# A change to a kernel

A Trainium2 kernel in Tile. Each change is traced through the code before it is run; then its result is given, and at the end why.

## The inputs

From the reference program:

~~~python
D_MODEL = 1024
BATCH = 1
SEQ = 256
DEPTH = 2
GRID_W = 64
CTX_LEN = 256
N_MIXERS = 4
Q_BLOCK = 128
ROPE_BASE = 10000.0
EPS = 1e-6
ADA_CHUNKS = 6
RET_HEADS = 4
RET_DK = D_MODEL // RET_HEADS
RET_DV = 2 * RET_DK
RET_CHUNK = 128
DIFF_HEADS = 8
DIFF_DH = D_MODEL // (2 * DIFF_HEADS)
DIFF_DV = 2 * DIFF_DH
NA_HEADS = 16
NA_DH = D_MODEL // NA_HEADS
NA_WIN_H = 8
NA_WIN_W = 16
MLA_HEADS = 16
MLA_Q_RANK = 256
MLA_KV_RANK = 128
MLA_NOPE = 64
MLA_ROPE = 32
MLA_V = 64
MLA_QK = MLA_NOPE + MLA_ROPE
FFN_HIDDEN = -(-8 * D_MODEL // (3 * 256)) * 256
HEAD_DIM = 64
ROT_DIM = HEAD_DIM // 4
ROPE_THETA = 500000.0
A_Q_HEADS = 8
A_KV_HEADS = 2
A_WINDOW = 128
B_GROUPS = ((128, 1), (512, 4), (2048, 16))
N_B_GROUPS = 3
B_HEADS_PER_GROUP = 4
D_FF = 4 * D_MODEL
PLE_DIM = 256
N_BRANCHES = 2
LN_EPS = 1e-5
DEEPNORM_ALPHA = (2 * DEPTH) ** 0.25
DEEPNORM_BETA = (8 * DEPTH) ** -0.25
A_Q_W = A_Q_HEADS * HEAD_DIM
A_KV_W = A_KV_HEADS * HEAD_DIM
B_W = B_HEADS * HEAD_DIM
def setup_inputs(seed=0):
    out = dict(first_inputs(seed))
    for name, value in second_inputs(seed + 1).items():
        if name != "x":
            out[name + "_2"] = value
    return out
def setup_inputs(seed=0):
    import zlib
    import numpy as np
    out = dict(_drawn_inputs(seed))
    spreads = {}
    factors = {'ret_norm_g': 8.0,
     'diff_q_norm_g': 8.0,
     'diff_k_norm_g': 8.0,
     'diff_lambda': 8.0,
     'diff_subln_g': 28.014,
     'b_gate_2': 8.0,
     'a_sink_2': 59.026,
     'w_branch_a_2': 3.319,
     'w_branch_b_2': 4.367,
     'b_ple_gate_2': 5.841}
    for name, (base, spread) in spreads.items():
        noise = np.random.default_rng([zlib.crc32(name.encode()), seed]).standard_normal(out[name].shape)
        drawn = base * np.exp(spread * noise) if base else spread * noise
        out[name] = __import__('jax').numpy.asarray(drawn.astype(out[name].dtype))
    for name, factor in factors.items():
        out[name] = (out[name] * factor).astype(out[name].dtype)
    return out
~~~

## The kernel

This version passes the check below. Parts that the changes do not touch are left out, as marked.

~~~python
import math
from contextlib import ExitStack
import concourse.bass as bass
import concourse.tile as tile
from concourse import bass_isa, mybir
from concourse._compat import with_exitstack
F32 = mybir.dt.float32
F32R = mybir.dt.float32r
BF16 = mybir.dt.bfloat16
AF = mybir.ActivationFunctionType
OP = mybir.AluOpType
AX = mybir.AxisListType
# ... lines 13 to 16 left out
ALPHA = 4.0 ** 0.25
# ... lines 18 to 24 left out
def tile_blocks(ctx: ExitStack, tc: tile.TileContext, a, out, stop=None):
# ... lines 26 to 39 left out
    def t2(dt=F32):
        return tp.tile([128, 512], dt, tag="t2", name="t2", bufs=4)
# ... lines 42 to 56 left out
        pe.matmul(ps, lh, rl, start=start, stop=False)
        pe.matmul(ps, lh, rh, start=False, stop=False)
        pe.matmul(ps, ll, rh, start=False, stop=stop)
    mhalf = st.tile([128, 8], F32, name="mhalf")
    pool.memset(mhalf, -0.5)
    act.activation(tiny(8), mhalf, AF.Tanh)
# ... lines 63 to 93 left out
    def rsqrt(src, n, scale, eps):
        v = tiny(8)[:, :n]
        dve.tensor_scalar(v, src, scale, eps, op0=OP.mult, op1=OP.add)
# ... lines 97 to 99 left out
    def split(src, hi, lo):
        return act.activation(hi, src, AF.Copy), dve.tensor_sub(lo, src, f(hi))
    def raw_units(src, kc, n):
        step = 1024 // n
        for k0 in range(0, kc, step):
            kk = min(step, kc - k0)
            r = wp.tile([128, 1024], F32, tag="raw", name="raw", bufs=3)[:, :kk * n]
            piece = src[:, k0:k0 + kk]
# ... lines 108 to 113 left out
            yield k0, kk, r
# ... lines 115 to 117 left out
    def step(after=None):
# ... lines 119 to 144 left out
    def units(src, kc, n):
        for k0, kk, r in raw_units(src, kc, n):
# ... lines 147 to 152 left out
            yield k0, kk, hv, lv
    def rows_view(w):
        return w.rearrange("(k p) n -> p k n", p=128)
    def proj_tok(src, kc, tiles, n=512, t_outer=0):
        ps = [acc(cols=n) for _ in tiles]
        held = []
        for k0, kk, h, l in units(src, kc, n):
            held.append((k0, kk, h, l))
            if k0 + kk < kc and k0 + kk > kc - t_outer:
                continue
            for p, (x, t0) in zip(ps, tiles):
                for j0, jj, hh, ll in held:
                    for k in range(jj):
                        kg_ = j0 + k
                        mm3(p, x.hi(kg_, t0, t0 + 128), x.lo(kg_, t0, t0 + 128), hh[:, k], ll[:, k],
                            kg_ == 0, kg_ == kc - 1)
            held = []
            yield None
        yield ps
    def run(g):
        r = None
        for r in g:
            pass
        return r
    def proj_feat(src, kc, n, x, t0, t1):
        ps = [acc(cols=t1 - t0) for _ in range(n // 128)]
        for k0, kk, h, l in units(src, kc, n):
            for i, p in enumerate(ps):
                for k in range(kk):
                    kg_ = k0 + k
                    w = slice(i * 128, (i + 1) * 128)
# ... lines 184 to 186 left out
    def rms_rows(xt):
        junk = t2().bitcast(BF16)
# ... lines 189 to 192 left out
        dve.tensor_scalar(ss[:, 2:3], ss[:, 0:1], 1.0 / D, RMS_EPS, op0=OP.mult, op1=OP.add)
        dve.scalar_tensor_tensor(ss[:, 2:3], ss[:, 1:2], 1.0 / D, ss[:, 2:3], op0=OP.mult, op1=OP.add)
# ... lines 195 to 198 left out
        act.activation(xn[1], xt[:, 512:1024], AF.Copy, scale=r)
# ... lines 200 to 207 left out
    def ln_rows(xt):
        mean, r = ln_stats(xt)
        nb = tiny(1)
        dve.scalar_tensor_tensor(nb, mean, -1.0, r, op0=OP.mult, op1=OP.mult)
        x0, x1 = xt[:, 0:512], xt[:, 512:1024]
        act.activation(x1, x1, AF.Identity, scale=r, bias=nb)
# ... lines 214 to 216 left out
        ps = tr()
# ... lines 218 to 222 left out
    def affine(src, c, hi, lo, sc, sh):
        v = t2().rearrange("p (c t) -> p c t", c=2)
        act.activation(v[:, 0], src[:, 0], AF.Identity, scale=sc(c), bias=sh(c))
        dve.tensor_scalar(v[:, 1], src[:, 1], sc(c + 1), sh(c + 1), op0=OP.mult, op1=OP.add)
        split(v, hi, lo)
    def feat_tile(xn, t, x, sc=None, sh=None):
        for k in (0, 4):
# ... lines 230 to 233 left out
            if sc:
                src, v = v, t2().rearrange("p (c t) -> p c t", c=4)
                for i in range(4):
                    if i % 2:
                        dve.tensor_scalar(v[:, i], src[:, i], sc(k + i), sh(k + i), op0=OP.mult, op1=OP.add)
                    else:
                        act.activation(v[:, i], src[:, i], AF.Identity, scale=sc(k + i), bias=sh(k + i))
            last = split(v, x.quad(k, t * 128, True), x.quad(k, t * 128, False))
        return last
    def proj_last(src, kc, tiles, epi, feat, lag=-6):
        ps = [[acc(), acc()] for _ in tiles] if len(tiles) == 2 else None
        assert ps or kc == 4
        def cols(k0, k1, n):
            return units(src[:, k0:k1, n * 512:(n + 1) * 512], k1 - k0, 512)
        for u in range(0, kc - 4, 2):
            for n in range(2):
                for _, kk, h, l in cols(u, u + 2, n):
                    for p, (x, t0) in zip(ps, tiles):
# ... lines 252 to 257 left out
        for t, (x, t0) in enumerate(tiles):
# ... lines 259 to 264 left out
            if t:
                last = feat(t - 1) if t < 3 else (feat(t - 1), last)[1]
            epi(t, p)
        if len(tiles) == 4:
# ... lines 269 to 276 left out
    def split_scaled(src, col, hi, lo):
        act.activation(hi, src, AF.Copy, scale=col)
        dve.scalar_tensor_tensor(lo, src, col, f(hi), op0=OP.mult, op1=OP.subtract)
# ... lines 280 to 290 left out
    act.activation(tc_, cT, AF.Tanh, scale=0.5)
    sT = st.tile([128, 16], F32, name="sT")
    dve.scalar_tensor_tensor(sT, tc_, 1.0, cT, op0=OP.add, op1=OP.mult)
# ... lines 294 to 306 left out
    def ada_first(q, w):
        for c in range(2):
# ... lines 309 to 314 left out
            s = t2()[0:2, 0:256]
            act.activation(s, ps, AF.Copy)
# ... lines 317 to 319 left out
            dve.scalar_tensor_tensor(mods[0][:, c, q * 2:q * 2 + 2], pt, float(c),
                                     adab[:, 0, c, q * 2:q * 2 + 2].unsqueeze(2).to_broadcast([128, 2, 2]),
                                     op0=OP.add, op1=OP.add)
    def ada_cols(l, c, n, streams, gates=None, scratch=None):
        ac = [tp.tile([128, 512], F32, tag="ad", name="ad", bufs=2) for _ in streams]
        lo, cs = c * D + n * 512, slice(n * 512, (n + 1) * 512)
# ... lines 326 to 328 left out
        for k in range(8):
            r = wp.tile([128, 512], F32, tag="rb", name="rb", bufs=2)
            nc.sync.dma_start(r, a["ada_w"][l, k * 128:(k + 1) * 128, lo:lo + 512])
            for s in streams:
# ... lines 333 to 335 left out
                else:
                    dve.scalar_tensor_tensor(ac[s], r, w, ac[s], op0=OP.mult, op1=OP.add)
            if k < 7:
                yield
        for s in streams:
            for h in range(2):
                cs = slice(n * 512 + h * 256, n * 512 + h * 256 + 256)
                rt = tp.tile([128, 256], F32, tag="ar", name="ar", bufs=1)
                pool.partition_all_reduce(rt, ac[s][:, h * 256:h * 256 + 256], 128, bass_isa.ReduceOp.add)
# ... lines 345 to 348 left out
                else:
# ... lines 350 to 352 left out
                    dve.tensor_reduce(m, rv, AX.X, OP.add)
                    j = n * 4 + h * 2
                    dve.scalar_tensor_tensor(mods[l][:, c, j:j + 2, s], m, 1.0 if c in (1, 4) else 0.0,
                                             adab[:, l, c, j:j + 2], op0=OP.add, op1=OP.add)
        yield
    def mod_fns(l, c, s):
        return (lambda k: mods[l][:, c + 1, k, s:s + 1]), (lambda k: mods[l][:, c, k, s:s + 1])
    def modulator(l, c, xs, acts):
        norm = {}
        def epi(t):
            norm[t] = rms_rows(xs[t])
        def feat(t):
            x, col, s = acts(t)
            return feat_tile(norm[t], col, x, *mod_fns(l, c, s))
        return epi, feat
    def gated(xt, ps, gate, n):
        cs = slice(n * 512, (n + 1) * 512)
        t = t2()
# ... lines 371 to 383 left out
    for s, xt in enumerate((x_lat, x_ctx)):
        xn = [rms_rows(t) for t in xt]
        v = slot(f"A{s}", F32).rearrange("p (c t) -> p c t", t=256)
        for k in range(0, 8, 2):
# ... lines 388 to 390 left out
            else:
                act.activation(v[:, k:k + 2], ps, AF.Copy)
# ... lines 393 to 398 left out
    dve.tensor_scalar(lg_d, lg_e, 2.0, None, op0=OP.add)
# ... lines 400 to 406 left out
    for n in (17, 15, 13, 11, 9, 7, 5, 3, 1):
        dve.tensor_tensor(lg_p, lg_p, lg_q, op=OP.mult)
        dve.tensor_scalar(lg_p, lg_p, 1.0 / n, None, op0=OP.add)
# ... lines 410 to 412 left out
    dve.scalar_tensor_tensor(log_gamma, lg_p, -2.0, log_gamma, op0=OP.mult, op1=OP.add)
# ... lines 414 to 429 left out
    def ret_decay(h):
# ... lines 431 to 433 left out
        u, v = t2(), t2()
        act.activation(u, cb1, AF.Exp, scale=lf, bias=lg256[:, h:h + 1])
        act.activation(v, cb1, AF.Exp, scale=lg_neg[:, 4 + h:5 + h], bias=lg256[:, 4 + h:5 + h])
        dve.tensor_tensor(dt[:, :, 0:256], v2(u), v2(v), op=OP.add)
        u, v = t2(), t2()
# ... lines 439 to 446 left out
    def ret_qk(g, qk, qkl):
        ps = run(g)
        for t in range(4):
            if t < 2:
                s, v = t2(), t2()
# ... lines 452 to 460 left out
            else:
                s = t2()
                act.activation(s, ps[t], AF.Copy)
            tk = slice(t * 128, (t + 1) * 128)
            to_feat(s, qk[:, :, tk], qkl[:, :, tk])
    def ret_in(h, g=None):
        qk, qkl = slot("A0"), slot("A1")
        qkv, qklv = [t.rearrange("p (c t) -> p c t", t=512) for t in (qk, qkl)]
        ret_qk(g or proj_tok(ret_qk_src(h), 8, tok4), qkv, qklv)
        vh, vl = [slot(t).rearrange("p (t d) -> p t d", t=4) for t in ("A2", "A3")]
        ps = run(proj_tok(wr[:, :, 2048 + h * 512:2560 + h * 512], 8, tok4))
# ... lines 472 to 474 left out
    def ret_scores(qk, qkl, dt):
        loc = slot("P4").rearrange("p (l j i) -> p l j i", l=2, j=2)
        cro = slot("P8").rearrange("p (l j i) -> p l j i", l=2, j=2)
        for c in range(2):
            for j in range(2):
# ... lines 480 to 482 left out
                kt = slice(c * 256 + j * 128, c * 256 + j * 128 + 128)
# ... lines 484 to 489 left out
    def ret_gate(h):
        sg = slot("A6", F32).rearrange("p (c t) -> p c t", c=4)
        ps = proj_feat(wr[:, :, 4096 + h * 512:4608 + h * 512], 8, 512, h0, 0, 512)
        for c in range(4):
            th = t2()
            act.activation(th, ps[c], AF.Tanh, scale=0.5)
            dve.scalar_tensor_tensor(th, th, 1.0, ps[c], op0=OP.add, op1=OP.mult)
            act.activation(sg[:, c], th, AF.Copy, scale=ret_gh[:, h * 4 + c:h * 4 + c + 1])
        return sg
    def ret_av(loc, cro, vh, vl, sg, place):
        z, zl = [slot(p) for p in place]
        zv, zlv = [t.rearrange("p (c t) -> p c t", c=4) for t in (z, zl)]
        def post(t, ps):
# ... lines 503 to 508 left out
            nb = tiny(1)
            dve.scalar_tensor_tensor(nb, mv[:, 0:1], -1.0, r, op0=OP.mult, op1=OP.mult)
            act.activation(on, ps, AF.Identity, scale=r, bias=nb)
# ... lines 512 to 514 left out
            tk = slice(t * 128, (t + 1) * 128)
# ... lines 516 to 532 left out
    def ret_out(h, z, gates):
        xs = x_lat + x_ctx
        for n in range(2):
            src = wro[:, h * 4:h * 4 + 4, n * 512:(n + 1) * 512]
            ps = run(proj_tok(src, 4, [(z, t * 128) for t in range(4)]))
            for t in range(4):
                gated(xs[t], ps[t], gates[t // 2], n)
    first = proj_tok(ret_qk_src(0), 8, tok4)
# ... lines 541 to 571 left out
    epi, feat = modulator(0, 3, x_all, lambda t: (h1, t, t // 2))
    def gated_all(xs, gates, epi):
        def f_(t, ps):
            for n in range(2):
                gated(xs[t], ps[n], gates[t // 2], n)
            epi(t)
        return f_
    proj_last(wro[:, 12:16], 4, [(pend, t * 128) for t in range(4)], gated_all(x_all, gates, epi), feat)
    feat(3)
    def done(name, xs):
        if stop != name:
            return False
        for t, x in enumerate(xs):
# ... lines 585 to 588 left out
    lamv = t2()[:, 0:256]
    pool.dma_start(lamv, a["lam"].partition_broadcast(128))
    ropeD = t2()[:, 0:256]
    pool.dma_start(ropeD, a["diff_cst"])
    ropeD_c, ropeD_s = [ropeD[:, i * 128:(i + 1) * 128].rearrange("p (t d) -> p t d", t=2) for i in range(2)]
    prod = t2()[:, 0:128].rearrange("p (a d) -> p a d", a=2)
# ... lines 595 to 597 left out
    dve.tensor_reduce(lsum, prod, AX.X, OP.add)
# ... lines 599 to 602 left out
    dve.tensor_scalar(nlam, nlam, -LAMBDA_INIT, None, op0=OP.add)
    sub_gain = st.tile([128, 1], F32, name="sub_gain")
    dve.tensor_scalar(sub_gain, sub_col, 1.0 - LAMBDA_INIT, None, op0=OP.mult)
    def gain_tables(g, scale, tabs):
        gs = t2()[:, 0:64]
        dve.tensor_scalar(gs, g, scale, None, op0=OP.mult)
# ... lines 609 to 619 left out
    def swiglu(l, x, ntok, cols, places, xs, gates, first_split, ends):
# ... lines 621 to 623 left out
        for part, (c0, c1) in enumerate(cols):
            hid = [None] * (c1 - c0)
            for c in range(c0, c1, 2):
# ... lines 627 to 636 left out
                for p, q in spans:
                    ps = [[acc(cols=q - p) for _ in range(2)] for _ in range(2)]
                    for g in range(2):
                        for k0, kk, h, lo in held[g]:
                            for s in range(2):
                                w = slice(s * 128, s * 128 + 128)
# ... lines 643 to 645 left out
                    for s in range(2):
                        i = (c - c0) % per + s
                        u = t2()[:, 0:q - p]
                        act.activation(u, ps[0][s], AF.Tanh, scale=0.5)
                        dve.scalar_tensor_tensor(u, u, 1.0, ps[0][s], op0=OP.add, op1=OP.mult)
# ... lines 651 to 654 left out
            tiles = [(hx, t * 128) for t in range(nt)]
            last = part == len(cols) - 1
            if not last or nt > 2:
                c1_ = c1 - 4 if last else c1
                for n in range(2):
                    ps = run(proj_tok(w2[:, c0:c1_, n * 512:(n + 1) * 512], c1_ - c0, tiles))
                    for t in range(nt):
                        gated(xs[t], ps[t], gates[t // 2], n)
            if last:
                if nt > 2:
                    k_ = c1 - c0 - 4
                    hx = Act(lambda k, p, q, hx=hx: hx.hi(k + k_, p, q), lambda k, p, q, hx=hx: hx.lo(k + k_, p, q))
                    tiles, c0 = [(hx, t * 128) for t in range(nt)], c1 - 4
                epi, feat = ends()
                proj_last(w2[:, c0:c1], c1 - c0, tiles, gated_all(xs, gates, epi), feat, -14)
                return feat
    gates = [slot("G0", F32), slot("G1", F32)]
    scratch = dr.tile([1, D], F32, name="gate_row")
    background("gate", 1, [ada_cols(0, 5, n, (0, 1), gates) for n in range(2)])
    background("mods", 1.6, [ada_cols(1, c, n, (0, 1)) for c in (0, 1) for n in range(2)])
    background("mods", 2.2, [ada_cols(1, 2, n, (0,), scratch=scratch) for n in range(2)])
    background("mods2", 2.2, [ada_cols(1, c, n, (0,)) for c in (3, 4) for n in range(2)])
    hl1, hc1 = [None] * 2
    def l1_in():
        nonlocal hl1, hc1
        require("mods")
        hl1, hc1 = act256(slot("H0"), slot("H1")), act256(slot("H2"), slot("H3"))
        return modulator(1, 0, x_all, lambda t: ((hl1, hc1)[t // 2], t % 2, t // 2))
    feat = swiglu(0, h1, 512, [(0, 12), (12, 22)], [("A0", "A1"), ("A2", "A3"), ("A4", "A5")], x_all, gates, 1, l1_in)
    if done("L0", x_all):
        return
    feat(3)
    wd = rows_view(a["diff_w_in"][0])
    tok2 = [(hl1, 0), (hl1, 128)]
    tokd = tok2 + [(hc1, 0), (hc1, 128)]
    def head_norm(ps, tab, t):
        u, v = t2(), t2()
        g3 = lambda x: x.rearrange("p (h d) -> p h d", h=8)
        act.activation(u, ps, AF.Square)
        ss = tiny(8)
        dve.tensor_reduce(ss, g3(u), AX.X, OP.add)
        r = rsqrt(ss, 8, 1.0 / 64, RMS_EPS)
        dve.tensor_tensor(g3(v), g3(ps), r.unsqueeze(2).to_broadcast([128, 8, 64]), op=OP.mult)
        if t is None:
            return v
        w = t2()
        v5, w5 = [x.rearrange("p (h r q d) -> p h r q d", h=8, r=2, q=2) for x in (v, w)]
        s5 = tab[:, 1, t].rearrange("p (r q d) -> p r q d", r=2, q=2)
        for q in range(2):
            for r in range(2):
                dve.tensor_tensor(w5[:, :, r, q], v5[:, :, r, 1 - q],
                                  s5[:, r, q].unsqueeze(1).to_broadcast([128, 8, 16]), op=OP.mult)
        dve.tensor_tensor(g3(u), g3(v), tab[:, 0, t].unsqueeze(1).to_broadcast([128, 8, 64]), op=OP.mult)
        dve.tensor_add(u, u, w)
        return u
    qh, ql = [slot(t).rearrange("p (h t) -> p h t", h=8) for t in ("A0", "A1")]
    def proj_pairs(src, groups):
        held = []
        for tiles in groups:
            ps = [acc() for _ in tiles]
            for i in range(4):
                if len(held) == i:
                    held.append(next(ws) if i else next(ws := units(src, 8, 512)))
                k0, kk, h, l = held[i]
                for p, (x, t0) in zip(ps, tiles):
                    for k in range(k0, k0 + kk):
# ... lines 721 to 726 stand in the diff
            yield
        for t in range(2):
            tk = slice(t * 128, (t + 1) * 128)
            to_feat(head_norm(ps[t], qtab, t), qh[:, n * 4:n * 4 + 4, tk], ql[:, n * 4:n * 4 + 4, tk], ps[t])
    def diff_k(n, places):
        kv[n, 0] = [slot(t).rearrange("p (h t) -> p h t", h=4) for t in places]
        ctx = 0
        for ps in proj_pairs(wd[:, :, 1024 + n * 512:1536 + n * 512], lat_ctx):
            if ps:
                for t in range(2):
                    tk = slice(ctx * 256 + t * 128, ctx * 256 + t * 128 + 128)
                    s = head_norm(ps[t], ktab, None if ctx else t)
                    to_feat(s, kv[n, 0][0][:, :, tk], kv[n, 0][1][:, :, tk], ps[t], kg_col if ctx else None)
                ctx = 1
            yield
    def diff_v(n, places):
        vh, vl = [slot(t).rearrange("p (t d) -> p t d", t=4) for t in places]
        ctx = 0
        for ps in proj_pairs(wd[:, :, 2048 + n * 512:2560 + n * 512], lat_ctx):
            if ps:
                for t in range(2):
                    split(ps[t], vh[:, ctx * 2 + t], vl[:, ctx * 2 + t])
                ctx = 1
            yield
        kv[n, 1] = [vh, vl]
    kv = {}
    sums = st.tile([128, 2, 16], F32, name="sums")
    def diff_attend():
        exps, pts, ons = {}, {}, {}
        def col(m, j, t):
            i = (j // 2) * 4 + t * 2 + j % 2
            return sums[:, m, i:i + 1]
        def score(j, t):
            kh, kl = kv[j // 4, 0]
            tk = slice(t * 128, t * 128 + 128)
            exps[j, t] = []
            for m in range(2):
                ps = sc()
                pr = slice(m * 64, m * 64 + 64)
                mm3(ps, qh[pr, j, tk], ql[pr, j, tk], kh[pr, j % 4], kl[pr, j % 4], True, True)
                nm = tiny(1)
                dve.tensor_reduce(nm, ps, AX.X, OP.max, negate=True)
                ex = ta()
                act.activation(ex, ps, AF.Exp, bias=nm, accum_out=col(m, j, t))
                exps[j, t].append(ex)
        def combine(j, t):
            if t == 0:
                pts[j] = [slot(g)[:, 0:1024].rearrange("p (c t) -> p c t", c=4) for g in (("P4", "C0"), ("X2", "X3"))[j % 2]]
            e0, e1 = exps.pop((j, t))
            w = tiny(2)
            dve.reciprocal(w[:, 0:1], col(1, j, t))
            dve.scalar_tensor_tensor(w[:, 1:2], col(0, j, t), nlam, w[:, 0:1], op0=OP.mult, op1=OP.mult)
            dve.scalar_tensor_tensor(e0, e1, w[:, 1:2], e0, op0=OP.mult, op1=OP.add)
            to_feat(e0, *[p[:, :, t * 128:t * 128 + 128] for p in pts[j]])
        def values(j):
            vh, vl = kv[j // 4, 1]
            pt = pts.pop(j)
            ps = tr(cols=256)
            dv = slice((j % 4) * 128, (j % 4) * 128 + 128)
            for c in range(4):
                mm3(ps, vh[:, c, dv], vl[:, c, dv], pt[0][:, c], pt[1][:, c], c == 0, c == 3)
            if j % 2 == 0:
                ons[0] = wp.tile([128, 512], F32, tag="rb", name="rb", bufs=2)
            act.activation(ons[0][:, (j % 2) * 256:(j % 2) * 256 + 256], ps, AF.Copy)
        def pair(p):
# ... lines 792 to 801 left out
            dve.tensor_reduce(sq, g4(u), AX.X, OP.add)
# ... lines 803 to 813 left out
        for u in range(20):
# ... lines 815 to 827 left out
            yield
    def weave(main, other, every=1):
        r, i = None, 0
        for r in main:
            i += 1
            if i % every == 0:
                next(other, None)
        return r
    def alongside(main, other, before):
        for i, _ in enumerate(main, 1):
            for _ in range(before.count(i)):
                next(other, None)
    o_ = []
    od = Act(lambda k, p, q: o_[k // 2][0][:, k % 2, p:q], lambda k, p, q: o_[k // 2][1][:, k % 2, p:q])
    wdo = rows_view(a["diff_w_out"][0])
    def diff_out():
        ps = [[acc() for _ in range(2)] for _ in range(2)]
        held = []
        for p in range(4):
            for n in range(2):
                for k0, kk, h, l in units(wdo[:, p * 2:p * 2 + 2, n * 512:(n + 1) * 512], 2, 512):
                    held.append((n, p * 2, kk, h, l))
                if p < 3:
                    for t in range(2):
                        out_mm(ps, t, held)
                    held = []
                    yield
        for t in range(2):
            out_mm(ps, t, held)
            if t:
                feat(0)
            epi(t, ps[t])
        yield
    def out_mm(ps, t, held):
        tk = (t * 128, t * 128 + 128)
        for n, k0, kk, h, l in held:
            for k in range(kk):
                mm3(ps[t][n], od.hi(k0 + k, *tk), od.lo(k0 + k, *tk), h[:, k], l[:, k], k0 + k == 0, k0 + k == 7)
    streams = {"q": diff_q(0), "Q": diff_q(1), "k": diff_k(0, ("A2", "A3")), "v": diff_v(0, ("A4", "A5")),
               "K": diff_k(1, ("A6", "P8")), "V": diff_v(1, ("A2", "A3")), "a": diff_attend(), "o": diff_out()}
    def emit(order):
        for c in order:
            next(streams[c], None)
    emit('qqqqqqvvvvvvvvvvvkkkkkkkkkk')
    gates = [slot("G0", F32)]
    act.dma_start(gates[0], scratch[0].partition_broadcast(128))
    for n in range(2):
        ns = slice(n * 512, (n + 1) * 512)
        b = t2()
        act.dma_start(b, a["ada_b"][1, 2 * D + n * 512:2 * D + n * 512 + 512].partition_broadcast(128))
        dve.tensor_add(gates[0][:, ns], gates[0][:, ns], b)
    emit('QQaQQaQQKaKKaKKaKKaKKaKaVVaVVVaVVVaVVVa')
    require("mods2")
    epi, feat = modulator(1, 3, x_lat, lambda t: (h2, t, 0))
    epi = gated_all(x_lat, gates, epi)
    h2 = act256(slot("H0"), slot("H1"))
    emit('oaoaoaoaoaoaaaoo')
    feat(1)
    if done("diff", x_lat):
        return
    gates = [slot("G0", F32)]
    background("gate", 0.5, [ada_cols(1, 5, n, (0,), gates) for n in range(2)])
    hm = None
    def l2_in():
        nonlocal hm
# ... lines 893 to 899 stand in the diff
    pool.dma_start(m0, a["masks"][:, 0:1024])
    pool.dma_start(m1, a["masks"][:, 1024:1536])
    mask_a = m0[:, 0:512].rearrange("p (t k) -> p t k", t=2)
    mask_b = [m0[:, 512:1024].rearrange("p (t k) -> p t k", t=2),
              m1[:, 0:256].unsqueeze(1).to_broadcast([128, 2, 256]),
              m1[:, 256:512].unsqueeze(1).to_broadcast([128, 2, 256])]
    gbh = st.tile([128, 2, 16], F32, name="gbh")
    dve.tensor_scalar(gbh, gate_b, 0.5, None, op0=OP.mult)
    xs = x_lat
    def gain(l, i):
        g, b = slot("X2", F32), slot("X3", F32)
        names = (("ln1_g_2", "ln1_b_2"), ("ln2_g_2", "ln2_b_2"))[i // 2]
        pool.dma_start(g, a[names[0]][l].partition_broadcast(128))
        pool.dma_start(b, a[names[1]][l].partition_broadcast(128))
        return g, b
    def post_norm(l, i, late=-150):
        g, b = gain(l, i)
        with tc.high_priority(offset=late):
            for t in range(2):
                dve.tensor_tensor(xs[t], xs[t], g, op=OP.mult)
                dve.tensor_add(xs[t], xs[t], b)
    for l in range(2):
        wi = rows_view(a["w_in_2"][l])
        tokm = [(hm, 0), (hm, 128)]
        qka = [slot(t)[:, 0:1536].rearrange("p (h t) -> p h t", t=256) for t in ("A0", "A1")]
        qb = [slot(t)[:, 0:1536].rearrange("p (h t) -> p h t", t=256) for t in ("A2", "A3")]
        kb = [slot(t)[:, 0:1536].rearrange("p (h t) -> p h t", t=256) for t in ("A4", "A5")]
        va_t = [slot("G1"), slot("D4")]
        vb_t = [slot("P8"), slot("A6"), slot("P4")]
        for t in va_t + vb_t:
            pool.memset(f(t), 0.0)
        def va(kt, hl, kvh, odd):
            o = hl * 320 + kvh * 128 + (0 if odd else 64)
            return va_t[kt][:, o:o + 128]
        def vb_place(pair, arr):
            if pair < 4:
                return vb_t[pair // 2], arr * 384 + (pair % 2) * 192
            if pair == 4:
                return vb_t[2], arr * 192
            return vb_t[arr // 2], 1536 + (arr % 2) * 192
        def vb(kt, hl, head):
            t, o = vb_place(head // 2, kt * 2 + hl)
            o += (head % 2) * 64
            return t[:, o:o + 128]
        def rope(s, c0, nh, t):
            x = s[:, c0:c0 + nh * 64].rearrange("p (h d) -> p h d", d=64)
            uv = tp.tile([128, 512], F32, tag="ad", name="ad", bufs=2)[:, 0:256]
            u, v = [uv[:, i * 128:i * 128 + nh * 16].rearrange("p (h d) -> p h d", d=16) for i in range(2)]
            dve.tensor_tensor(u, x[:, :, 0:16], rope2_c[:, t].unsqueeze(1).to_broadcast([128, nh, 16]), op=OP.mult)
            for q in range(2):
                dve.tensor_tensor(v[:, :, q * 8:q * 8 + 8], x[:, :, 8 - q * 8:16 - q * 8],
                                   rope2_s[:, t, q * 8:q * 8 + 8].unsqueeze(1).to_broadcast([128, nh, 8]), op=OP.mult)
            dve.tensor_add(x[:, :, 0:16], u, v)
        def pairs_to_feat(srcs, npairs, dst, p0):
            for p in range(0, npairs, 2):
                m = min(2, npairs - p)
                ps = tr(cols=m * 256)
                for i in range(m):
                    for t in range(2):
                        pe.transpose(ps[:, i * 256 + t * 128:i * 256 + t * 128 + 128],
                                     srcs[t][:, (p + i) * 128:(p + i + 1) * 128], ident)
                split(ps.rearrange("p (c t) -> p c t", c=m), dst[0][:, p0 + p:p0 + p + m], dst[1][:, p0 + p:p0 + p + m])
        def v_split(ps, views):
# ... lines 963 to 969 stand in the diff
                if nb == 1:
                    s3 = ps[t][:, 128:256].rearrange("p (g d) -> p g d", g=2)
                    o3 = [va_t[t][:, hl * 320 + 64:hl * 320 + 320].rearrange("p (g z) -> p g z", g=2)[:, :, 0:64] for hl in range(2)]
                    split(s3, *o3)
                if nb >= 4:
                    h0_ = 0 if nb == 4 else 4
                    for pr in (0, 2) if nb == 4 else (2, 4, 5):
                        if nb == 4 and pr:
                            continue
                        npr = 1 if pr >= 4 else 2
                        c0 = (256 if nb == 4 else 0) + (pr * 2 - h0_) * 64
                        s4 = ps[t][:, c0:c0 + npr * 128].rearrange("p (a b d) -> p a b d", a=npr, b=2)
                        o4 = []
                        for hl in range(2):
                            vt, o = vb_place(pr, t * 2 + hl)
                            o4.append(vt[:, o:o + npr * 192].rearrange("p (a b d) -> p a b d", a=npr, b=3)[:, :, 0:3:2])
                        split(s4, *o4)
                if nb == 5:
                    continue
                s = t2()
                if nb in (0, 2):
                    act.activation(s, ps[t], AF.Copy, scale=0.125)
                    rope(s, 0, 8, t)
                elif nb == 1:
                    act.activation(s[:, 0:128], ps[t][:, 0:128], AF.Copy)
                    act.activation(s[:, 256:512], ps[t][:, 256:512], AF.Copy, scale=0.125)
                    rope(s, 0, 2, t)
                    rope(s, 256, 4, t)
                    dup = t2()[:, 0:256]
                    act.copy(dup.rearrange("p (g b d) -> p g b d", g=2, b=2),
                                     s[:, 0:128].rearrange("p (g d) -> p g d", g=2).unsqueeze(2).to_broadcast([128, 2, 2, 64]))
                    srcs.append((dup, s[:, 256:512]))
                else:
                    w = 512 if nb == 3 else 256
                    act.activation(s[:, 0:w], ps[t][:, 0:w], AF.Copy)
                    rope(s, 0, w // 64, t)
                if nb != 1:
                    srcs.append(s)
            if nb == 0:
                pairs_to_feat(srcs, 4, qka, 0)
            elif nb == 1:
                pairs_to_feat([s[0] for s in srcs], 2, qka, 4)
                pairs_to_feat([s[1] for s in srcs], 2, qb, 0)
            elif nb == 2:
                pairs_to_feat(srcs, 4, qb, 2)
            elif nb == 3:
                pairs_to_feat(srcs, 4, kb, 0)
            elif nb == 4:
                pairs_to_feat(srcs, 2, kb, 4)
        def scores(q, k, base, qp, kp, mask, mx):
            s = ta().rearrange("p (t k) -> p t k", t=2)
            pr = slice(base, base + 64)
            for t in range(2):
                ps = sc(cols=256)
                tk = slice(t * 128, t * 128 + 128)
                mm3(ps, q[0][pr, qp, tk], q[1][pr, qp, tk], k[0][pr, kp], k[1][pr, kp], True, True)
                dve.tensor_tensor_reduce(out=s[:, t], in0=ps, in1=mask[:, t], scale=1.0, scalar=-3e38, op0=OP.add,
                                         op1=OP.max, accum_out=mx[:, t:t + 1])
            return s
        def probs_to_feat(s, hi, lo):
            ps = tr()
            for k in range(2):
                for t in range(2):
# ... lines 1033 to 1044 left out
        def weigh(s, r, ps, v, first, last):
            dve.tensor_scalar(s[:, 0], s[:, 0], r[:, 0:1], None, op0=OP.mult)
            act.activation(s[:, 1], s[:, 1], AF.Copy, scale=r[:, 1:2])
            pt = place()
            probs_to_feat(s, pt[:, 0], pt[:, 1])
            for kt in range(2):
                ks = slice(kt * 256, kt * 256 + 256)
                mm3(ps, v(kt, 0), v(kt, 1), pt[:, 0, ks], pt[:, 1, ks], first and kt == 0, last and kt == 1)
        def attend_a():
# ... lines 1054 to 1057 left out
            def finish(h, s, mx):
# ... lines 1059 to 1065 left out
                dve.tensor_tensor(sm, sm, es, op=OP.add)
# ... lines 1067 to 1074 left out
            for h in range(8):
# ... lines 1076 to 1079 left out
                yield
            finish(*last)
            yield
        def attend_b():
# ... lines 1084 to 1087 left out
            def soft(ss, mx):
# ... lines 1089 to 1095 left out
                dve.tensor_reduce(sd, sm.rearrange("p g t -> p t g"), AX.X, OP.add)
# ... lines 1097 to 1101 left out
            for g in range(3):
                ss.append(start(0, g, mx))
                yield
            for n in range(4):
# ... lines 1106 to 1109 left out
                for g in range(3):
# ... lines 1111 to 1115 left out
                    yield
                if n % 2:
                    split(out[0], ob[0][:, n // 2], ob[1][:, n // 2])
                ss, mx = nxt, nmx
        def gating():
            gt = [slot(t, F32).rearrange("p (c t) -> p c t", t=256) for t in ("A0", "A1")]
            for c in range(0, 16, 2):
                ps = [acc(cols=256) for _ in range(2)]
                for k0, kk, h, lo in units(wi[:, :, 3072 + c * 128:3328 + c * 128], 8, 256):
                    yield
                    for i in range(2):
                        w = slice(i * 128, (i + 1) * 128)
                        for k in range(kk):
                            mm3(ps[i], h[:, k, w], lo[:, k, w], hm.hi(k0 + k, 0, 256), hm.lo(k0 + k, 0, 256),
                                k0 + k == 0, k0 + k == 7)
                for i in range(2):
                    act.activation(gt[c // 8][:, c % 8 + i], ps[i], AF.Tanh, scale=0.5, bias=gbh[:, l, c + i:c + i + 1])
            yield gt
        run(qkv(0))
        run(qkv(1))
        att = attend_a()
        for nb in (2, 3, 4, 5):
            weave(qkv(nb), att, 2)
        run(att)
        att = attend_b()
        gt = weave(gating(), att)
        run(att)
        xoa = Act(lambda k, p, q: oa[0][:, k, p:q], lambda k, p, q: oa[1][:, k, p:q])
        xob = Act(lambda k, p, q: ob[0][:, k, p:q], lambda k, p, q: ob[1][:, k, p:q])
        wa, wb = rows_view(a["w_branch_a_2"][l]), rows_view(a["w_branch_b_2"][l])
        mm = act256(slot("A4"), slot("A5"))
        for c in range(0, 8, 2):
            cs = slice(c * 128, c * 128 + 256)
            ya = proj_feat(wa[:, :, cs], 4, 256, xoa, 0, 256)
            yb = proj_feat(wb[:, :, cs], 2, 256, xob, 0, 256)
            for i in range(2):
                u = t2()
                dve.scalar_tensor_tensor(u[:, 0:256], gt[0][:, c + i], 1.0, ya[i], op0=OP.add, op1=OP.mult)
                dve.scalar_tensor_tensor(u[:, 256:512], gt[1][:, c + i], 1.0, yb[i], op0=OP.add, op1=OP.mult)
                dve.tensor_add(u[:, 0:256], u[:, 0:256], u[:, 256:512])
                act.activation(mm.hv[:, c + i], u[:, 0:256], AF.Copy, scale=0.5)
                dve.scalar_tensor_tensor(mm.lv[:, c + i], u[:, 0:256], 0.5, f(mm.hv[:, c + i]), op0=OP.mult, op1=OP.subtract)
        hp = act256(slot("H0"), slot("H1"))
        rows = {}
        def epi(t, ps):
            for n in range(2):
                x = xs[t][:, n * 512:(n + 1) * 512]
                dve.scalar_tensor_tensor(x, x, ALPHA, ps[n], op0=OP.mult, op1=OP.add)
            rows[t] = ln_rows(xs[t])
        def feat(t):
            feat_tile(rows[t], t, hp, lambda c: lnv[:, l, 0, c:c + 1], lambda c: lnv[:, l, 1, c:c + 1])
        pin = t2()
        pool.dma_start(pin.rearrange("p (k t) -> p k t", k=2), rows_view(a["pT"][l]))
        psp = slot("G0")
        split(pin, psp[:, 0:512], psp[:, 512:1024])
        pv = psp.rearrange("p (l k t) -> p l k t", l=2, k=2)
        xp = Act(lambda k, p, q: pv[:, 0, k, p:q], lambda k, p, q: pv[:, 1, k, p:q])
        bple = slot("D4", F32)
        pool.dma_start(bple, a["b_ple_gate_2"][l].partition_broadcast(128))
        wg, wp_ = rows_view(a["w_ple_gate_2"][l]), rows_view(a["w_ple_2"][l])
        proj_last(rows_view(a["w_out_2"][l]), 8, [(mm, 0), (mm, 128)], epi, feat)
        ple = [slot("G1", F32), slot("P4", F32)]
        for n in range(2):
# ... lines 1179 to 1188 stand in the diff
        for c in range(0, 32, 2):
            if c % 8 == 0:
                th, tl = [slot(p).rearrange("p (c t) -> p c t", t=256) for p in places[c // 8]]
            for i, ps in enumerate(proj_feat(wu[:, :, c * 128:c * 128 + 256], 8, 256, hp, 0, 256)):
                u = t2()
                act.activation(u[:, 0:256], ps, AF.Relu)
                dve.tensor_tensor(u[:, 256:512], u[:, 0:256], u[:, 0:256], op=OP.mult)
                j = c % 8 + i
# ... lines 1197 to 1213 stand in the diff
        else:
            g2, b2 = gain(1, 2)
        def epi(t, ps):
            for n in range(2):
                x = xs[t][:, n * 512:(n + 1) * 512]
                dve.tensor_tensor(x, x, ps[n], op=OP.add)
            if l == 0:
                rows[t] = ln_rows(xs[t])
                return
            mean, r = ln_stats(xs[t])
            for n in range(2):
                ns = slice(n * 512, (n + 1) * 512)
                x = xs[t][:, ns]
                dve.scalar_tensor_tensor(x, x, mean, g2[:, ns], op0=OP.subtract, op1=OP.mult)
                dve.scalar_tensor_tensor(x, x, r, b2[:, ns], op0=OP.mult, op1=OP.add)
                nc.sync.dma_start(out[t * 128:(t + 1) * 128, ns], x)
        def feat(t):
# ... lines 1231 to 1237 stand in the diff
    import numpy as np
    g = lambda n: np.asarray(i[n], dtype=np.float32) if np.asarray(i[n]).dtype == np.float32 else np.asarray(i[n])
    f32 = np.float32
    r = {}
    r["x"] = g("x")[0]
    r["ctx"] = g("ctx")[0]
    for n in ("ada_w", "ada_b", "ret_w_in", "ret_w_out", "diff_w_in", "diff_w_out", "ffn_w_in", "ffn_w_out",
              "w_in_2", "w_branch_a_2", "w_branch_b_2", "w_out_2", "w_up_2", "w_down_2", "w_ple_gate_2",
              "b_ple_gate_2", "w_ple_2", "ln1_g_2", "ln1_b_2", "ln2_g_2", "ln2_b_2"):
        r[n] = g(n)
    r["pT"] = g("p_2")[:, 0].transpose(0, 2, 1)
    def feat(v):
        return v.reshape(-1, v.shape[-1] // 128, 128).transpose(2, 0, 1)
    c = np.stack([feat(g("c"))[:, 0], feat(g("c_ctx")[None])[:, 0]], axis=-1).reshape(128, 16)
    ln = np.stack([g(n) for n in ("ln1_g_2", "ln1_b_2", "ln2_g_2", "ln2_b_2")], axis=1)
    r["vec"] = np.concatenate([c, feat(g("ada_b")).reshape(128, 96), feat(g("ret_norm_g")).reshape(128, 16),
                               feat(g("b_gate_2")).reshape(128, 32), feat(ln.reshape(8, 1024)).reshape(128, 64),
                               np.tile(g("diff_k_norm_g").reshape(-1), 2)[:, None], g("diff_subln_g").reshape(-1)[:, None]], axis=1)
    r["row"] = np.concatenate([g(n).reshape(-1) for n in ("ret_decay_logit", "diff_q_norm_g", "diff_k_norm_g", "a_sink_2")])
    r["lam"] = g("diff_lambda").reshape(-1)
    pos = np.arange(256)
    def rope2d(d):
        half, qt = d // 2, d // 4
        inv = np.power(f32(10000.0), -np.arange(qt, dtype=f32) / f32(qt)).astype(f32)
        cs, sn = [], []
        for p in (pos // 64, pos % 64):
            ang = (p.astype(f32)[:, None] * inv[None, :]).astype(f32).astype(np.float64)
            cs += [np.cos(ang), np.cos(ang)]
            sn += [-np.sin(ang), np.sin(ang)]
        return [tiles(np.concatenate(v, axis=1).astype(f32)) for v in (cs, sn)]
    def tiles(m):
        return m.reshape(2, 128, -1).transpose(1, 0, 2).reshape(128, -1)
    inv2 = np.power(f32(500000.0), -np.arange(0, 16, 2, dtype=f32) / f32(16)).astype(f32)
    ang2 = (pos.astype(f32)[:, None] * inv2[None, :]).astype(f32).astype(np.float64)
    r2c = tiles(np.concatenate([np.cos(ang2)] * 2, axis=1).astype(f32))
    r2s = tiles(np.concatenate([-np.sin(ang2), np.sin(ang2)], axis=1).astype(f32))
    r["cst"] = np.concatenate([np.eye(128, dtype=f32), r2c, r2s], axis=1)
    r["diff_cst"] = np.concatenate(rope2d(64), axis=1)
    rel = tiles((pos[None, :] - pos[:, None]).astype(f32))
    r["ret_cst"] = np.concatenate([rel] + rope2d(256), axis=1)
    dist = np.abs(pos[:, None] - pos[None, :])
    neg = f32(-1e30)
    m = lambda ok: np.where(ok, f32(0), neg).astype(f32)
    r["masks"] = np.concatenate([tiles(m(dist <= 128)), tiles(m(dist <= 64)), tiles(m(dist % 4 == 0))[:, :256],
                                 tiles(m(dist % 16 == 0))[:, :256]], axis=1)
    return {k: np.ascontiguousarray(v) for k, v in r.items()}
_OUTS = [((1, 256, 1024), 'float32')]
def kernel(**inputs):
    import numpy as _np
    import concourse.bacc as _bacc
    import concourse.tile as _tile
    from concourse import mybir as _mybir
    from concourse.bass_utils import run_bass_kernel_spmd as _run
    nc = _bacc.Bacc("TRN2", target_bir_lowering=False, num_devices=1)
    arrays, aps = {}, {}
    for name, arr in _layouts(inputs).items():
        arrays[f"in_{name}_dram"] = arr
        aps[name] = nc.dram_tensor(f"in_{name}_dram", arr.shape, _mybir.dt.from_np(arr.dtype), kind="ExternalInput").ap()
    out = nc.dram_tensor("out_0_dram", (256, 1024), _mybir.dt.float32, kind="ExternalOutput").ap()
    with _tile.TileContext(nc, schedule_with_timeline_sim=True) as tc:
        tile_blocks(tc, aps, out)
    r = _run(nc, [arrays], core_ids=[0])
    return r.results[0]["out_0_dram"].reshape(1, 256, 1024)
~~~

## The check

Each version is built for the chip and then run in the instruction-level simulator with its race detector on. The run must end, and the outputs must be finite and agree with the reference within bounds. A version can fail by a data race, a semaphore race, a deadlock, NaN or inf, wrong values, a read of memory that it has not written, or a refusal by the build. The simulator fills memory that was never written with NaN and refuses most reads of bytes that still belong to an earlier tile. Tile gives a tile its slot at its first write; tiles of one tag take their slots in the order in which the code first writes them, while other ready work may be reordered; a deadlock over slots is found when the kernel is built.

## Change 1, to the kernel above

~~~diff
--- before.py
+++ after.py
@@ -721,6 +721,14 @@
                         mm3(p, x.hi(k, t0, t0 + 128), x.lo(k, t0, t0 + 128), h[:, k - k0], l[:, k - k0], k == 0, k == 7)
                 yield None
             yield ps
+    def proj_ahead(src, tiles, between):
+        ps = []
+        for r in proj_pairs(src, [[t] for t in tiles]):
+            if r:
+                ps += r
+                if len(ps) == 1:
+                    between()
+        yield ps
     lat_ctx = [tok2, [(hc1, 0), (hc1, 128)]]
     def diff_q(n):
         for ps in proj_pairs(wd[:, :, n * 512:(n + 1) * 512], [tok2]):
@@ -893,7 +901,6 @@
         hm = act256(slot("H2"), slot("H3"))
         return (lambda t: None), (lambda t: feat_tile([x_lat[t][:, 0:512], x_lat[t][:, 512:1024]], t, hm))
     feat = swiglu(1, h2, 256, [(0, 22)], [("A0", "A3"), ("A1", "A4"), ("A2", "A5")], x_lat, gates, 0, l2_in)
-    feat(1)
     if done("L1", x_lat):
         return
     m0, m1 = slot("C0", F32), slot("C1", F32)
@@ -963,7 +970,7 @@
             for src, hi, lo in views:
                 split(src, hi, lo)
         def qkv(nb):
-            for ps in proj_tok(wi[:, :, nb * 512:(nb + 1) * 512], 8, tokm):
+            for ps in proj_ahead(wi[:, :, 0:512], tokm, lambda: feat(1)) if nb == 0 else proj_tok(wi[:, :, nb * 512:(nb + 1) * 512], 8, tokm):
                 yield
             srcs = []
             for t in range(2):
@@ -1179,10 +1186,21 @@
             pl = run(proj_tok(wp_[:, :, n * 512:(n + 1) * 512], 2, [(xp, 0), (xp, 128)]))
             for t in range(2):
                 act.activation(ple[n][:, t * 512:t * 512 + 512], pl[t], AF.Copy)
-        feat(1)
+        feat1 = lambda: feat(1)
         post_norm(l, 0)
         if done(f"mix{l}", xs):
             return
+        for n in range(2):
+            ns = slice(n * 512, (n + 1) * 512)
+            pg = run(proj_ahead(wg[:, :, ns], [(hp, 0), (hp, 128)], (lambda: None) if n else feat1))
+            for t in range(2):
+                u = t2()
+                dve.tensor_tensor(u, pg[t], bple[:, ns], op=OP.add)
+                act.activation(u, u, AF.Tanh, scale=0.5)
+                dve.scalar_tensor_tensor(u, u, 1.0, ple[n][:, t * 512:t * 512 + 512], op0=OP.add, op1=OP.mult)
+                x = xs[t][:, ns]
+                act.activation(x, x, AF.Copy, scale=ALPHA)
+                dve.scalar_tensor_tensor(x, u, 0.5, x, op0=OP.mult, op1=OP.add)
         places = [("A0", "A4"), ("A1", "A5"), ("A2", "A6"), ("A3", "P8")]
         wu = rows_view(a["w_up_2"][l])
         hid = []
@@ -1197,17 +1215,6 @@
                 split(u[:, 256:512], th[:, j], tl[:, j])
                 hid.append((th[:, j], tl[:, j]))
         hx = Act(lambda k, p, q: hid[k][0][:, p:q], lambda k, p, q: hid[k][1][:, p:q])
-        for n in range(2):
-            ns = slice(n * 512, (n + 1) * 512)
-            pg = run(proj_tok(wg[:, :, ns], 8, [(hp, 0), (hp, 128)]))
-            for t in range(2):
-                u = t2()
-                dve.tensor_tensor(u, pg[t], bple[:, ns], op=OP.add)
-                act.activation(u, u, AF.Tanh, scale=0.5)
-                dve.scalar_tensor_tensor(u, u, 1.0, ple[n][:, t * 512:t * 512 + 512], op0=OP.add, op1=OP.mult)
-                x = xs[t][:, ns]
-                act.activation(x, x, AF.Copy, scale=ALPHA)
-                dve.scalar_tensor_tensor(x, u, 0.5, x, op0=OP.mult, op1=OP.add)
         rows = {}
         if l == 0:
             hm = act256(slot("H2"), slot("H3"))
@@ -1231,7 +1238,6 @@
             if l == 0:
                 feat_tile(rows[t], t, hm, lambda c: lnv[:, 0, 2, c:c + 1], lambda c: lnv[:, 0, 3, c:c + 1])
         proj_last(rows_view(a["w_down_2"][l]), 32, [(hx, 0), (hx, 128)], epi, feat)
-        feat(1)
         if l == 0:
             post_norm(0, 2)
 def _layouts(i):
~~~

### Trace

1. The diff, in order.
   - Hunk 721 adds `proj_ahead`: it runs `proj_pairs` with one token tile per group and calls `between()` after the first accumulator is complete.
   - Hunk 893 removes `feat(1)` after the second `swiglu`. That call wrote token half 128:256 of `hm` (slots H2 and H3).
   - Hunk 963 makes `qkv(0)` use `proj_ahead` with `lambda: feat(1)`. It covers both `l = 0` and `l = 1`.
   - Hunk 1179 replaces `feat(1)` after the mixer with a deferred `feat1`, and moves the PLE gate loop (`wg`, `bple`, `ple`, `xs`) ahead of the up-projection. `feat1` now comes after `post_norm(l, 0)`.
   - Hunk 1197 deletes the gate loop at its old place.
   - Hunk 1231 removes `feat(1)` after the down-projection.

2. `proj_ahead` itself. For `src` of 8 k-blocks and n = 512, `step = 1024 // 512 = 2`, so `units` gives four units with k0 = 0, 2, 4, 6. In the first group i = 0..3, `if len(held) == i` fetches each unit. In the second group `held` has length 4, so nothing is fetched and the same weights are used again. `yield None` is falsy and `yield ps` gives a list of one accumulator. After the first list `len(ps) == 1` and `between()` runs; after the second the length is 2 and it does not. The last `yield ps` gives two accumulators in tile order, which is what `qkv` and `run` use. Each chain starts at `k == 0` and stops at `k == 7`, so it is complete.

3. Does holding four split units starve a tag? The buffer counts of `hv` and `lv` are on lines left out. `diff_k` already holds the same four 512-column units across two groups through `lat_ctx`, so the number held is not new. What `between` adds are transposes, a split and `t2` tiles, whose printed count is 4 buffers. `feat_tile` uses one `t2` per k group for the affine form and consumes it in `split`. None of these waits on the second group's matmuls by a printed line. No cycle shows, although the left-out counts prevent a full proof.

4. `qkv(0)` at `l = 0`. Which function is `feat`? `for l in range(2)` opens no function scope, so `feat` is one variable of `tile_blocks`, and the lambda reads it when called. At this time it is the value returned by `swiglu`, namely `lambda t: feat_tile([x_lat[t][:, 0:512], x_lat[t][:, 512:1024]], t, hm)`. `hm` is still the tile from `l2_in`. `feat(0)` was called inside `proj_last` by `if t: last = feat(t - 1)`. The first group of `qkv(0)` reads tokens 0..127; then `feat(1)` writes 128..255; then the second group reads them. No printed line between changes `x_lat[1]`. The write precedes the read in the trace, and Tile orders it.

5. The mixer stage. `feat` is then the mixer's `def feat(t)`, with `hp`, `rows` and `lnv[:, l, 0, c:c + 1]`, and the call happens inside the same trip, so `l` and `hp` are right. `feat(0)` wrote `hp` tokens 0..127. `run(proj_ahead(wg..., feat1))` for n = 0 writes tokens 128..255 before the second group reads them. For n = 1 `between` is `lambda: None`, and both halves exist. The up-projection follows and reads a complete `hp`.

6. Does `feat1` read the same rows as before? Previously `feat(1)` came before `post_norm`; now `post_norm` first emits `dve.tensor_tensor(xs[t], xs[t], g, op=OP.mult)` and `dve.tensor_add(xs[t], xs[t], b)`. `ln_rows` works in place: `act.activation(x1, x1, AF.Identity, scale=r, bias=nb)`, with `x0, x1` views of `xt`. Its return line is left out. If it returns those views, `feat_tile` now transposes rows already multiplied by g and shifted by b, then applies `lnv` gain and bias again. `high_priority(offset=late)` moves scheduling but cannot undo a dependency traced in this order. Whether values change depends on whether `ln1_g_2` is one and `ln1_b_2` zero, which the printed inputs do not show. This is a probable value fault for token tile 1, not a certain one.

7. The moved gate loop. It reads `bple` (slot D4, DMA before `proj_last`) and `ple[n]` (G1 and P4, both filled by the loop just above). Both are written before. It scales `xs` by ALPHA after `post_norm` and after `feat1`, and nothing in the up-projection reads `xs`. The down-projection's `epi` adds to `xs` later. The order of arithmetic on `xs` is unchanged. The new position also keeps D4, G1 and P4 clear of `places`, which name A0 to A6 and P8.

8. `qkv(0)` at `l = 1`. Now `feat` is the last one defined in trip 0:
   `if l == 0: feat_tile(rows[t], t, hm, ...)`.
   In trip 0, `hm = act256(slot("H2"), slot("H3"))` allocates new tiles, and `proj_last` calls `feat(0)` while `l` is 0, so tokens 0..127 are written. The removed `feat(1)` was also executed with `l = 0`. The new call is made in trip 1. Is `l` captured at definition? No default argument binds it; the function reads the enclosing variable, which is now 1. The test `if l == 0` is false and `feat(1)` emits nothing.

9. Consequence. No other printed line writes tokens 128..255 of this `hm`. The second group of `proj_ahead` takes `(hm, 128)` and reads `x.hi(k, 128, 256)` and `x.lo(k, 128, 256)` for k = 0..7. Slots H2 and H3 earlier held another `hm`, and before that `hc1`. The new tiles gained their slots at `feat(0)`, so the upper half holds bytes of an earlier tile. The check refuses that read. `post_norm(0, 2)` adds no writer of `hm`.

10. The last trip's removed `feat(1)` at `l = 1` did nothing before either, since its body is under `if l == 0`; its removal costs nothing.

11. Weighing. The unwritten half of `hm` in trip 1 is certain on every schedule and stops the run at the first tile-1 matmul of layer 1's `qkv(0)`. The double affine of step 6 would occur earlier in the trace, but it could only show in the final comparison, which is not reached. The forecast is a refused read of bytes that the current tile never wrote.

Verdict before the run: it reads memory that it has not written, or goes out of bounds (chance of passing: 3 in 100).

### Result

The version read memory that it had not written, or went out of bounds.

~~~text
RuntimeError: Attempt to read data for sbuf tensor H2_14919 (id: 2259) accessed memory that's potentially conflicting with
  - H2_10754 (line 39, id: 1683)
~~~

## Trying a fix

Steps 8 and 9 found this fault: H2_14919 (id 2259) matches trip 0's half-filled `hm`, H2_10754 (id 1683) an earlier H2 tile. `l` must be bound at definition. Both deferred calls also slipped behind `post_norm`, step 6's fault; each `post_norm` must follow its `feat(1)`.

~~~diff
--- before.py
+++ after.py
@@ -971,5 +971,9 @@
                 split(src, hi, lo)
         def qkv(nb):
-            for ps in proj_ahead(wi[:, :, 0:512], tokm, lambda: feat(1)) if nb == 0 else proj_tok(wi[:, :, nb * 512:(nb + 1) * 512], 8, tokm):
+            def between():
+                feat(1)
+                if l:
+                    post_norm(0, 2)
+            for ps in proj_ahead(wi[:, :, 0:512], tokm, between) if nb == 0 else proj_tok(wi[:, :, nb * 512:(nb + 1) * 512], 8, tokm):
                 yield
             srcs = []
@@ -1187,6 +1191,9 @@
             for t in range(2):
                 act.activation(ple[n][:, t * 512:t * 512 + 512], pl[t], AF.Copy)
-        feat1 = lambda: feat(1)
-        post_norm(l, 0)
+        def feat1():
+            feat(1)
+            post_norm(l, 0)
+        if stop == f"mix{l}":
+            feat1()
         if done(f"mix{l}", xs):
             return
@@ -1235,10 +1242,8 @@
                 dve.scalar_tensor_tensor(x, x, r, b2[:, ns], op0=OP.mult, op1=OP.add)
                 nc.sync.dma_start(out[t * 128:(t + 1) * 128, ns], x)
-        def feat(t):
+        def feat(t, l=l):
             if l == 0:
                 feat_tile(rows[t], t, hm, lambda c: lnv[:, 0, 2, c:c + 1], lambda c: lnv[:, 0, 3, c:c + 1])
         proj_last(rows_view(a["w_down_2"][l]), 32, [(hx, 0), (hx, 128)], epi, feat)
-        if l == 0:
-            post_norm(0, 2)
 def _layouts(i):
     import numpy as np
~~~

With `l=l` the call in trip 1 writes tokens 128..255 of `hm` before the second group reads them; `rows` and `hm` still name trip 0's objects then. Each `post_norm` follows the transposes of the rows it changes and precedes the next use of `xs`. The new risk is slot order: the X2 and X3 gain tiles are now written while four weight units are held. Nothing they wait for comes later, so a pass is likely. Chance of passing: 88 in 100.

The patched version passed the check.

The run confirms the `l=l` binding and both `post_norm` moves together; it was not run on a chip. This cures the fault and keeps the change; only `post_norm` is traced later. `post_norm` writes no part of `hm`, so it is `l=l` that removes the refused read. No run tested the moves alone: that unmoved ones harm values is a guess at `ln_rows`' left-out return, and the try's "Nothing they wait for comes later" rests on left-out slot lines too. "step 6's fault" covers the mixer's pair alone. No other printed place needs mending.

## Why change 1 failed

The rule is Python's late binding, from the code: a nested function looks up an outer name when it is called. Before the change, `feat(1)` ran in the trip that defined it, so in trip 0 the guard on `l` held. The refusal of an earlier tile's bytes is the stated check. A chip would be harmed: the write is never issued, so layer 1 would project stale activations for half the tokens (not run).

The trace in hindsight. Step 8 decided it, by asking whether `l` is bound at definition; step 9 followed that to the refused read. Step 6 rested on the left-out return line of `ln_rows`, and step 3 on the left-out buffer counts. The results show no slot deadlock at build, but do not settle step 6: the patched version runs `feat(1)` before `post_norm(l, 0)`, so its pass does not test the other order. The trace did not note that `post_norm(0, 2)` likewise preceded the delayed `feat(1)`; the patched version's `between` orders that pair too.

To carry over. When a call to a nested function is moved past a point where an outer name may be bound anew, as into a later loop trip, list each outer name it reads, such as `l` in its guard, and check its value at the new call. Then check that every half the next reader takes still has a writer.
